# A change to a kernel

A Trainium2 kernel in raw Bass. Each change is traced through the code before it is run; then its result is given, and at the end why.

## The inputs

From the reference program:

~~~python
D_MODEL = 1024
BATCH = 1
SEQ = 256
DEPTH = 2
CTX_LEN = 256
GRID_W = 64
W_A = D_MODEL // 4
A_GROUPS = 4
A_CHUNK = 128
W_B = D_MODEL // 4
CONV_W = 3
HEAD_DIM = 64
W_C = D_MODEL // 2
N_HEADS = W_C // HEAD_DIM
N_KV = 2
WINDOW = 128
BLOCK = 128
MIX_WIDTH = W_A + W_B + W_C
ROPE_BASE = 10000.0
QUARTER = HEAD_DIM // 4
ATTN_SCALE = HEAD_DIM ** -0.5
EPS = 1e-6
SPLITS = (W_A, 2 * W_A, 2 * W_A + W_B, 2 * W_A + 2 * W_B, 2 * W_A + 3 * W_B,
          2 * W_A + 3 * W_B + W_C, 2 * W_A + 3 * W_B + W_C + N_KV * HEAD_DIM)
KV_START = 2 * W_A + 3 * W_B + W_C
IN_COLS = KV_START + 2 * N_KV * HEAD_DIM
N_EXPERTS = 16
N_GROUPS = 4
EXPERTS_PER_GROUP = N_EXPERTS // N_GROUPS
TOP_K = 2
D_EXPERT = 512
kernel_name = "hybrid_parallel_mixer_diffusion_trunk"
_drawn_inputs = setup_inputs
def setup_inputs(seed: int = 0) -> dict:
    key = jax.random.key(seed)
    ks = jax.random.split(key, 24)
    f32 = jnp.float32
    def nrm(k, shape, s):
        return jax.random.normal(k, shape, f32) * s
    return {
        "x": nrm(ks[0], (BATCH, SEQ, D_MODEL), 1.0),
        "c": nrm(ks[1], (BATCH, D_MODEL), 1.0),
        "ctx": nrm(ks[2], (BATCH, CTX_LEN, D_MODEL), 1.0),
        "c_ctx": nrm(ks[3], (D_MODEL,), 1.0),
        "w_mod": nrm(ks[4], (DEPTH, D_MODEL, 6 * D_MODEL), 0.5 * D_MODEL ** -0.5),
        "b_mod": nrm(ks[5], (DEPTH, 6 * D_MODEL), 0.02),
        "norm1_g": 1.0 + nrm(ks[6], (DEPTH, D_MODEL), 0.02),
        "norm2_g": 1.0 + nrm(ks[7], (DEPTH, D_MODEL), 0.02),
        "w_in": nrm(ks[8], (DEPTH, D_MODEL, IN_COLS), D_MODEL ** -0.5),
        "gmlp_g": 1.0 + nrm(ks[9], (DEPTH, W_A), 0.02),
        "w_s": nrm(ks[10], (DEPTH, A_GROUPS, A_CHUNK, A_CHUNK), A_CHUNK ** -0.5),
        "b_s": nrm(ks[11], (DEPTH, A_GROUPS, A_CHUNK), 0.02),
        "conv_w": nrm(ks[12], (DEPTH, CONV_W, W_B), CONV_W ** -0.5),
        "attn_sink": nrm(ks[13], (DEPTH, N_HEADS), 0.5),
        "w_out": nrm(ks[14], (DEPTH, MIX_WIDTH, D_MODEL), MIX_WIDTH ** -0.5),
        "router_w": nrm(ks[15], (D_MODEL, N_EXPERTS), D_MODEL ** -0.5),
        "router_b": nrm(ks[16], (N_EXPERTS,), 0.01),
        "w_gate": nrm(ks[17], (DEPTH, N_EXPERTS, D_MODEL, D_EXPERT), D_MODEL ** -0.5),
        "w_up": nrm(ks[18], (DEPTH, N_EXPERTS, D_MODEL, D_EXPERT), D_MODEL ** -0.5),
        "w_down": nrm(ks[19], (DEPTH, N_EXPERTS, D_EXPERT, D_MODEL), D_EXPERT ** -0.5),
        "final_g": 1.0 + nrm(ks[20], (D_MODEL,), 0.02),
    }
def setup_inputs(seed=0):
    import zlib
    import numpy as np
    out = dict(_drawn_inputs(seed))
    spreads = {}
    factors = {'gmlp_g': 6.049, 'b_s': 8.0, 'attn_sink': 21.756, 'final_g': 8.779}
    for name, (base, spread) in spreads.items():
        noise = np.random.default_rng([zlib.crc32(name.encode()), seed]).standard_normal(out[name].shape)
        drawn = base * np.exp(spread * noise) if base else spread * noise
        out[name] = __import__('jax').numpy.asarray(drawn.astype(out[name].dtype))
    for name, factor in factors.items():
        out[name] = (out[name] * factor).astype(out[name].dtype)
    return out
~~~

## The kernel

This version passes the check below. Parts that the changes do not touch are left out, as marked.

~~~python
from contextlib import ExitStack
import numpy as np
import concourse.bass as bass
from concourse import mybir
F32 = mybir.dt.float32
I32 = mybir.dt.int32
U32 = mybir.dt.uint32
ALU = mybir.AluOpType
ACT = mybir.ActivationFunctionType
AX = mybir.AxisListType.X
P = 128
MB = 1 << 20
# ... lines 13 to 15 left out
SLOTS = 32
RING = 3
MASKED = -1e30
C_ID, C_COS, C_SIN, C_MASK, C_FOLD, C_COUNT = 0, 128, 256, 384, 640, 656
C_PLACE = 788
C_RANK = 789
N_CONST = 805
# ... lines 23 to 36 left out
    ], axis=1).astype(np.float32)
# ... lines 38 to 43 left out
    before = (np.arange(n_experts)[None, :] < np.arange(n_experts + 1)[:, None]).reshape(1, -1)
    return np.concatenate([i < j, np.ones((P, P)), np.tile(before, (P, 1))], axis=1).astype(np.float32)
class Stage:
    def __init__(self, sem, total):
        self.sem, self.total = sem, total
    def at(self, layer, n):
        return layer * self.total + n
# ... lines 51 to 61 left out
        self.eng, self.sem, self.n = eng, sem, 0
# ... lines 63 to 66 left out
    def link(self, ins):
        self.eng.wait_ge(self.sem, self.inc(ins))
    def passed(self):
        self.eng.sem_inc(self.sem, 1)
        self.n += 1
def hybrid_trunk(nc, x, c, ctx, c_ctx, w_mod, b_mod, norm1_g, norm2_g, w_in, gmlp_g, w_s, b_s,
                 conv_w, attn_sink, w_out, router_w, router_b, w_gate, w_up, w_down, final_g,
                 consts, rconsts, out):
    DEPTH, D, _ = w_mod.shape
    KD = D // P
    W_A = gmlp_g.shape[1]
    A_GROUPS = w_s.shape[1]
# ... lines 79 to 81 left out
    W_C = NH * HD
# ... lines 83 to 89 left out
    NE = w_gate.shape[1]
    FE = w_gate.shape[3]
    KF = FE // P
    NX, NALL = 2, 4
    MODW = 6 * D
    NTILE = 2 * NALL * P // SLOTS + 2 * NE + 4
    AHEAD = P // SLOTS
    Q = D // AHEAD
    NP = 3 * DEPTH
    HK = KD // 2
    MH = D // 2
    FIRST = 4
# ... lines 102 to 107 stand in the diff
    with es:
        def sb(name, shape, dt=F32):
            return es.enter_context(nc.sbuf_tensor(name, shape, dt))
        def sem(name):
            return es.enter_context(nc.semaphore(name))
        def lsem(name):
# ... lines 114 to 120 stand in the diff
        ybuf = sb("conv_y", [P, D])
        vbuf = sb("gmlp_v", [P, D])
        qkbuf = sb("qk_tokens", [P, NALL * (W_C + 256) + NALL * P])
        qtbuf = sb("q_k_transposed", [P, 4096])
        cst = sb("consts_sb", [P, N_CONST])
        mrow = sb("modulation_sums", [P, MH])
        esum = sb("sink_minus_max", [P, NH])
        wst = sb("w_s_transposed", [P, A_GROUPS, P])
        bsb = sb("b_s_rows", [P, 2, P])
        rwb = sb("router_w_sb", [P, KD, NE])
        mt = sb("layer_columns", [P, 32])
# ... lines 132 to 144 left out
        posf = sb("slot_numbers_f", [P, 2, NALL])
        posi = sb("slot_numbers", [P, 2, NALL], I32)
        wtk = sb("gate_weights", [P, 2, NALL])
        tab = [mrow[0:1, 32 * l:32 * l + 32].bitcast(I32) for l in range(DEPTH)]
        order = mrow[0:1, 64:64 + NE].bitcast(I32)
        def slot(n, a=0, m=SLOT):
            return big[:, (n % RING) * SLOT + a:(n % RING) * SLOT + a + m]
# ... lines 152 to 225 left out
        def wmodbuf(m):
# ... lines 227 to 229 left out
            return big[:, a:a + 4 * D].rearrange("p (k n) -> p k n", k=2)
# ... lines 231 to 238 stand in the diff
            return slot(1, KD * (W_C + KV2) + 1024 * t, 1024)
# ... lines 240 to 247 left out
        rows = qtbuf[:, 0:P]
        ws_raw = qtbuf[:, P:P + 512].rearrange("p (h q) -> p h q", h=A_GROUPS)
# ... lines 250 to 253 left out
        probt = [qkbuf[:, i * 1024:(i + 1) * 1024].rearrange("p (r k q) -> p r k q", r=2, k=4) for i in range(2)]
        h2 = qtbuf[:, :].rearrange("p (t n) -> p t n", t=NALL)
        hrow = [qkbuf[:, (4 + i) * Q:(5 + i) * Q] for i in range(2)]
# ... lines 257 to 263 stand in the diff
        place_diag = qkbuf[:, 0:512]
        gate_diag = qkbuf[:, 1024:1536]
        hits = qkbuf[:, 1024:1536].rearrange("p (k t) -> p k t", k=2)
        slots_equal = qkbuf[:, 1024:1792].rearrange("p (k t s) -> p k t s", k=2, t=NALL)
        onehot = qkbuf[:, 640:704].rearrange("p (t s) -> p t s", t=NX)
        equal = qkbuf[:, 704:832].rearrange("p (k t s) -> p k t s", k=2, t=NX)
        ones = qkbuf[:, 832:960]
# ... lines 271 to 278 stand in the diff
            return ap.rearrange("p (j n) -> p j n", j=AHEAD)
        def pick_bank(T):
            return pb[(6, 7, 2, 3)[T]]
# ... lines 282 to 288 stand in the diff
        pb = [es.enter_context(nc.psum_tensor(f"bank{i}", [P, 512], F32)) for i in range(2)]
        sums = es.enter_context(nc.psum_tensor("bank2to5", [P, 2048], F32))
# ... lines 291 to 309 left out
        s_rowsp = Stage(sem('s_rows_turned'), 2)
        s_cols = Stage(sem('s_columns_w_s_sink'), 3)
# ... lines 312 to 361 left out
        s_tot = Stage(sem("s_tile_total"), 1)
        s_zeros = sem('s_zeros')
        s_hz = sem('s_hsort_zero')
        s_scat = Stage(sem("s_scatter"), 128)
        GATE, UP, DOWN = (0, 2), (1, 3), (4, 5)
        s_we = [[sem(f"s_expert_{r}_{i}") for i in range(6)] for r in range(RING)]
        def weights_at(l, r, use):
            return (l * len(range(r, NE, RING)) + use) * 16
# ... lines 370 to 373 left out
        s_gu = lsem('s_gateup')
# ... lines 375 to 377 left out
        s_d = lsem('s_down')
        s_y = lsem('s_y')
# ... lines 380 to 390 stand in the diff
        s_ylow = [sem(f"s_lower_rows_gathered_{t}") for t in range(NX)]
        s_ylowc = sem("s_last_rows_stored_then_lower_of_context")
        s_yup = [sem(f"s_upper_rows_gathered_{t}") for t in range(NALL)]
        s_yl = Stage(sem("s_ylow_scaled"), 2)
        s_comb = Stage(sem("s_combined"), 4)
# ... lines 396 to 401 left out
        s_yz = sem("s_ysort_rest")
        s_pl = sem("s_pool_chain")
        s_dv = sem("s_dve_chain")
# ... lines 405 to 431 left out
            return 4 * (pair + 1) if pair < SUMMED[0] else 4 * SUMMED[0] + pair - SUMMED[0] + 1
# ... lines 433 to 439 stand in the diff
            return sum(turned(n) for n in range(upto))
# ... lines 441 to 446 left out
        def tiles(l):
# ... lines 448 to 460 left out
        N_ROWS = MT_GMLP + 2
# ... lines 462 to 476 left out
        def _(sp):
# ... lines 478 to 567 left out
            for l in range(DEPTH):
# ... lines 569 to 614 left out
                if early:
                    sp.wait_ge(s_we[(l + 2) % RING][GATE[1]], weights_at(l, (l + 2) % RING, 1))
# ... lines 617 to 624 left out
# ... lines 625 to 631 stand in the diff
                if l + 1 < DEPTH:
                    for s in range(NT[l] // 2):
                        sp.dma_start(vbuf[:, :] if s == 0 else ybuf[:, :], mod_part(l, s, 5)).then_inc(s_g2.sem, 16)
                else:
                    for j in range(AHEAD):
                        sp.dma_start(g2q[j * SLOTS:(j + 1) * SLOTS, :],
                                     mod_d[l, 0, 5 * D + j * Q:5 * D + (j + 1) * Q].partition_broadcast(SLOTS)).then_inc(s_g2q, 16)
                    sp.dma_start(vbuf[:, :], final_g.partition_broadcast(P)).then_inc(s_fg, 16)
# ... lines 640 to 686 left out
        def _(pool):
# ... lines 688 to 701 left out
            for l in range(DEPTH):
# ... lines 703 to 718 left out
                if l == 0:
# ... lines 720 to 723 left out
# ... lines 724 to 730 stand in the diff
                    inv_root(st[:, 3, t:t + 1], st[:, 2, t:t + 1], D).then_inc(s_r2.sem, 1)
# ... lines 732 to 738 stand in the diff
                    pool.wait_ge(s_h2.sem, s_h2.at(l, NT[l]))
                    nc.gpsimd.memset(ysb[0], 0.0).then_inc(s_y[l], 1)
# ... lines 741 to 750 left out
                pool.wait_ge(s_tot.sem, s_tot.at(l, 1))
                pairs = pool.value_load(tab[l][0:1, NE + 1:NE + 2], min_val=NE - 2, max_val=NTILE // 2 - 4)
                with pool.Fori(0, pairs) as n:
                    for i in range(2):
                        pool.wait_ge(s_hT[l], n * 2 + (3 + i))
                        for q in range(AHEAD):
                            pool.dma_start(hrow[i][q * SLOTS:(q + 1) * SLOTS, :],
# ... lines 758 to 786 stand in the diff
                inv_root(st[:, 1, t:t + 1], st[:, 0, t:t + 1], D).then_inc(s_rf, 1)
        @block.scalar
        def _(act):
# ... lines 790 to 796 left out
            def columns1(l, t):
                act.wait_ge(s_ta.sem, s_ta.at(l, 2 * t + 1))
                bank, s = h1_bank(l, t, 0), t // NX
                if l == 0 and t < NX:
                    ins = nc.scalar.copy(ht(l)[:, 0:HK, t * P:(t + 1) * P], bank[:, :].rearrange("p (k t) -> p k t", k=HK))
                else:
                    for k in range(HK):
                        ins = nc.scalar.activation(ht(l)[:, k, t * P:(t + 1) * P], bank[:, k * P:(k + 1) * P], ACT.Identity,
                                                   scale=a1t[:, s, k:k + 1], bias=sht[:, s, k:k + 1])
                ins.then_inc(s_tA.sem, 1)
# ... lines 807 to 819 left out
            for l in range(DEPTH):
# ... lines 821 to 939 left out
                for n in range(1, 2 * NT[l]):
# ... lines 941 to 953 left out
                    if t >= 0:
                        act.wait_ge(s_ox.sem, s_ox.at(l, NT[l] + t + 1))
                        nc.scalar.activation(h2[:, t, :], xres[:, t, :], ACT.Square, accum_out=st[:, 2, t:t + 1]).then_inc(s_ss2.sem, 1)
# ... lines 957 to 959 left out
                def silu(T):
                    act.wait_ge(s_gu[l], T + 1)
# ... lines 962 to 976 stand in the diff
                        act.wait_ge(s_yd[i], stored * 64)
                    nc.scalar.copy(ysb[i], down_bank(l)[:, 0:Q]).then_inc(s_y[l], 1)
                    act.wait_ge(s_y[l], T + 2)
                    tile_rows = slice(T * SLOTS, (T + 1) * SLOTS) if isinstance(T, int) else bass.ds(T * SLOTS, SLOTS)
                    for q in range(AHEAD):
                        act.dma_start(ysort[tile_rows, q * Q:(q + 1) * Q], ysb[i][q * SLOTS:(q + 1) * SLOTS, :]).then_inc(s_yd[i], 16)
                silu(0)
                for T in range(1, AHEAD):
                    silu(T)
# ... lines 986 to 998 stand in the diff
                nc.scalar.activation(quarters_of(hr(l, t)), final_x(t), ACT.Square, accum_out=st[:, 0, t:t + 1]).then_inc(s_ssf, 1)
        @block.tensor
        def _(pe):
            pe.wait_ge(s_const, 16)
            pe.wait_ge(s_cvec, 32)
            pe.transpose(pb[0][:, 0:16], work(0, 9216, 128)[0:16, :], ident[0:16, 0:16]).then_inc(s_ctp, 1)
# ... lines 1005 to 1026 left out
            def turn_mod(pair):
                pe.wait_ge(s_mh, pair + 1)
                for b in range(MH // P):
                    mm = pe.transpose(mod_bank(pair)[:, b * P:(b + 1) * P], mrow[:, b * P:(b + 1) * P], ident)
# ... lines 1031 to 1043 stand in the diff
                    for hf in range(2):
                        if t >= 2:
                            copied = s_tA if hf == 0 else s_tV
# ... lines 1047 to 1058 left out
                if l == 0:
                    for t in range(NX):
                        turn_h1(t)
                    pe.wait_ge(s_sct, 1)
# ... lines 1063 to 1073 stand in the diff
                        pe.wait_ge(s_rope.sem, s_rope.at(l, t + 1))
# ... lines 1075 to 1110 left out
                for n, (kind, i, _) in enumerate(J):
# ... lines 1112 to 1126 left out
                            pe.wait_ge(s_pV.sem, s_pV.at(l, evacuated(J, user + 1, "V")))
# ... lines 1128 to 1145 left out
                        turn_h1(n + 1)
# ... lines 1147 to 1153 stand in the diff
                        modulate(CHUNK_JOBS[n])
# ... lines 1155 to 1180 left out
                        pe.wait_ge(s_ptV.sem, s_ptV.at(l, pt_done(l, i, "V")))
# ... lines 1182 to 1296 left out
                def start_sums(j):
# ... lines 1298 to 1304 stand in the diff
                pe.wait_ge(s_route.sem, s_route.at(l, 1))
# ... lines 1306 to 1313 left out
                def gate_up(T, n, use, first):
# ... lines 1315 to 1325 left out
                    mm.then_inc(s_gu[l], 1)
                def down(T, n, use, first):
                    pe.wait_ge(s_aT[l], T + 1)
                    pe.wait_ge(s_y[l], T + 1)
                    for k in range(KF):
                        if first and k % 2 == 0:
                            arrived(n, 4 + k // 2, use)
                        for g in range(4):
# ... lines 1334 to 1345 stand in the diff
                        if isinstance(T, int) and t == NX - 1:
                            pe.wait_ge(s_h2.sem, s_h2.at(l, NT[l]))
                        for j in range(AHEAD):
# ... lines 1349 to 1351 left out
                def add_to_sums(T, last):
                    pe.wait_ge(s_sp, T + 2)
                    pe.wait_ge(s_y[l], T + 2)
                    for t in range(NX):
                        for j in range(AHEAD):
                            mm = pe.matmul(pb[2 + j][:, t * Q:(t + 1) * Q], spread[32 * j:32 * j + 32, t * P:(t + 1) * P], ysb[0][32 * j:32 * j + 32, :],
# ... lines 1358 to 1365 stand in the diff
                    pick(0)
                    pe.wait_ge(s_route.sem, s_route.at(l, 2))
                    hi = first_tile_index(1)
# ... lines 1369 to 1371 left out
                    lo = 0
                    for e in range(NE):
# ... lines 1374 to 1378 left out
                        lo = hi
                        if e == 0:
                            pe.wait_ge(s_route.sem, s_route.at(l, TAB_AT[l]))
                        if e + 2 <= NE:
                            hi = first_tile_index(e + 2)
# ... lines 1384 to 1386 left out
                hi = first_tile_index(1)
# ... lines 1388 to 1400 left out
                pick_first(3)
# ... lines 1402 to 1414 stand in the diff
            link = dv.link
            V = nc.vector
            def rows1(l, t):
                dve.wait_ge(s_r1.sem, s_r1.at(l, t + 1))
                if t >= 2:
                    dve.wait_ge(s_ta.sem, s_ta.at(l, 2 * (t - 1)))
                V.tensor_scalar(hr(l, t % 2), xres[:, t, :], st[:, 1, t:t + 1], None, ALU.mult).then_inc(s_hr.sem, 1)
            def partial_sums(i):
# ... lines 1423 to 1437 left out
                        link(ins)
# ... lines 1439 to 1445 stand in the diff
                link(V.tensor_tensor(sht[:, :, :], modt[:, l, 0, :, :], both(MT_BIAS), ALU.add))
                V.scalar_tensor_tensor(out=a1t[:, :, :], in0=a1s[:, :, :], scalar=1.0, in1=both(MT_N1),
                                       op0=ALU.add, op1=ALU.mult).then_inc(s_cols.sem, 1)
# ... lines 1449 to 1455 stand in the diff
                bank, s = h1_bank(l, t, 1), t // NX
                if l == 0 and t < NX:
                    ins = V.tensor_copy(ht(l)[:, HK:KD, t * P:(t + 1) * P], bank[:, :].rearrange("p (k t) -> p k t", k=HK))
                else:
                    for k in range(HK):
                        kk = HK + k
                        ins = V.tensor_scalar(ht(l)[:, kk, t * P:(t + 1) * P], bank[:, k * P:(k + 1) * P],
                                              a1t[:, s, kk:kk + 1], sht[:, s, kk:kk + 1], ALU.mult, ALU.add)
# ... lines 1464 to 1478 stand in the diff
                    columns1(l + 1, t // 2)
# ... lines 1480 to 1489 stand in the diff
                if l == 0:
                    rows1(l, 0)
                    rows1(l, 1)
# ... lines 1493 to 1814 left out
                def one_hot():
                    link(V.tensor_tensor(equal, cst[:, C_COUNT + 1:C_COUNT + 1 + SLOTS].unsqueeze(1).unsqueeze(1).broadcast_to([P, 2, NX, SLOTS]),
                                         posf[:, :, 0:NX].unsqueeze(3).broadcast_to([P, 2, NX, SLOTS]), ALU.is_equal))
                    return V.tensor_tensor(onehot, equal[:, 0], equal[:, 1], ALU.add)
                if l + 1 == DEPTH:
# ... lines 1820 to 1826 stand in the diff
# ... lines 1827 to 1831 left out
                    choose(0, SLOTS)
                    V.tensor_scalar(posi[:, :, 0:T_], posf[:, :, 0:T_], -1.0, None, ALU.add).then_inc(s_slot.sem, 1)
# ... lines 1834 to 1845 stand in the diff
                V.tensor_reduce(wtk[:, 0, 0:T_], t3(gate), AX, ALU.add).then_inc(s_route.sem, 1)
                def first_rows(T):
                    dve.wait_ge(s_first.sem, s_first.at(l, T + 1))
                    V.transpose(hTe.rearrange("p (b s) -> p b s", b=KD), in_blocks(pick_bank(T)[:, 0:Q], KD)).then_inc(s_hT[l], 1)
                def turn_rows(i, loaded):
                    dve.wait_ge(s_hrow[i], loaded * 64)
                    V.transpose(hTe.rearrange("p (b s) -> p b s", b=KD), in_blocks(hrow[i], KD)).then_inc(s_hT[l], 1)
                def product(T):
                    dve.wait_ge(s_si[l], T + 1)
                    if l + 1 == DEPTH:
                        dve.wait_ge(s_sp, T + 1)
                    elif not isinstance(T, int) or T > 0:
# ... lines 1858 to 1863 stand in the diff
                                          in_blocks(ae[:, c * P:(c + 1) * P], KF))
                    ins.then_inc(s_aT[l], 1)
                def turn_picked(T):
                    dve.wait_ge(s_pk, T + 1)
                    V.transpose(hTe.rearrange("p (b s) -> p b s", b=KD), in_blocks(pb[6][:, 0:Q], KD)).then_inc(s_hT[l], 1)
# ... lines 1869 to 1876 left out
                if l + 1 == DEPTH:
# ... lines 1878 to 1891 stand in the diff
                        turn_a()
# ... lines 1893 to 1905 left out
                for T in range(AHEAD - 1):
                    dve.wait_ge(s_gu[l], T + 1)
                    first_rows(T + 1)
                    product(T)
                    if T > 0:
                        dve.wait_ge(s_d[l], T)
# ... lines 1912 to 1945 stand in the diff
# ... lines 1946 to 1965 left out
    for i, (shape, dtype) in enumerate(_OUTS):
# ... lines 1967 to 1972 left out
~~~

## The check

Each version is built for the chip and then run in the instruction-level simulator with its race detector on. The run must end, and the outputs must be finite and agree with the reference within bounds. A version can fail by a data race, a semaphore race, a deadlock, NaN or inf, wrong values, a read of memory that it has not written, or a refusal by the build. The simulator fills memory that was never written with NaN and refuses most reads of bytes that still belong to an earlier tile.

## Change 1, to the kernel above

~~~diff
--- before.py
+++ after.py
@@ -102,6 +102,8 @@
     SUMMED = (4, 5)
     LATE = 5
     NZ = NTILE * SLOTS // P
+    NLAST = 3
+    YZ = (2 * NE - NLAST) * SLOTS // P
     NT = [NALL if l < DEPTH - 1 else NX for l in range(DEPTH)]
     LEAST = [2 if n == NALL else 1 for n in NT]
     es = ExitStack()
@@ -114,7 +116,7 @@
             return [sem(f"{name}_{l}") for l in range(DEPTH)]
         mod_d = nc.dram_tensor("mod_rows", [DEPTH, 2, MODW], F32).ap()
         hsort = nc.dram_tensor("h_by_expert", [NTILE * SLOTS, D], F32).ap()
-        ysort = nc.dram_tensor("y_by_expert", [NTILE * SLOTS, D], F32).ap()
+        ysort = nc.dram_tensor("y_by_expert", [(NTILE + NLAST) * SLOTS, D], F32).ap()
         SLOT = 2 * KD * FE + KF * D
         big = sb("weight_ring", [P, RING * SLOT])
         xres = sb("residual", [P, NALL, D])
@@ -231,8 +233,10 @@
         def partial(pair):
             return big[:, 4096:6144] if pair == LATE else work(0, 10240, 2048)
         def ybuf2(t, k):
+            if t < NX:
+                return slot(1, 10240 + 1024 * t, 1024)
             if t == NALL - 1:
-                return qkbuf[:, 1536 + 1024 * k:2560 + 1024 * k]
+                return qtbuf[:, 3072:4096]
             a = 4096 + 1024 * (2 * t + k)
             return big[:, a:a + 1024]
         def ylow(t):
@@ -257,7 +261,7 @@
         hTe = qkbuf[:, 6 * Q:7 * Q]
         sg = qkbuf[2 * SLOTS:P, 7 * Q:8 * Q]
         ae = qkbuf[0:2 * SLOTS, 7 * Q:8 * Q]
-        ysb = [qkbuf[:, (8 + i) * Q:(9 + i) * Q] for i in range(2)]
+        ysb = [qkbuf[:, (8 + i) * Q:(9 + i) * Q] for i in range(2)] + [qkbuf[:, 640:640 + Q]]
         aTe = qkbuf[:, 2 * Q:2 * Q + P]
         picked = qkbuf[:, 0:2 * Q].rearrange("p (t s) -> p t s", t=NALL)
         zeros = qkbuf[:, 2560:3584]
@@ -271,8 +275,19 @@
         place_rows = qkbuf[:, 2304:2816].rearrange("p (k t) -> p k t", k=2)
         gate_rows = qkbuf[:, 2816:3328].rearrange("p (k t) -> p k t", k=2)
         spread = qkbuf[:, 3328:3584]
+        late_equal = qkbuf[:, 2560:2560 + 4 * NLAST * SLOTS].rearrange("p (k t s) -> p k t s", k=2, t=NX)
+        late_onehot = qkbuf[:, 0:2 * NLAST * SLOTS].rearrange("p (t s) -> p t s", t=NX)
+        late_spread = [qkbuf[:, 2560 + 256 * i:2816 + 256 * i] for i in range(NLAST)]
+        halves, late_from, late_by = (mrow[:, 448 + i:449 + i] for i in range(3))
+        late_pos = mrow[:, 456:456 + 2 * NALL].rearrange("p (k t) -> p k t", k=2)
+        late_moved = mrow[:, 464:464 + 2 * NX].rearrange("p (k t) -> p k t", k=2)
+        late_rows = mrow[:, 472:472 + 2 * NX].bitcast(I32).rearrange("p (k t) -> p k t", k=2)
         g2q = ybuf[:, 0:Q]
         place = mt[:, 30:31]
+        def late_turned(i):
+            return pb[6 + i // 2][:, (i % 2) * 256:(i % 2) * 256 + 256]
+        def late_tile(i):
+            return slice((NTILE + i) * SLOTS, (NTILE + i + 1) * SLOTS)
         def final_x(t):
             return sums[:, :].rearrange("p (j t n) -> p t j n", j=AHEAD, t=NX)[:, t]
         def quarters_of(ap):
@@ -282,7 +297,9 @@
         def gate_bank(l):
             return pb[0 if l + 1 < DEPTH else 1]
         def down_bank(l):
-            return pb[4 if l + 1 < DEPTH else 0]
+            return pb[1 if l + 1 < DEPTH else 0]
+        def small_bank(l, i):
+            return pb[2 + i if l == 0 else 6 + i]
         def in_blocks(ap, n):
             return ap.rearrange("p (i b) -> p b i", b=n)
         ident = cst[:, C_ID:C_ID + P]
@@ -380,11 +397,12 @@
         s_yd = [sem(f's_ystored_{i}') for i in range(2)]
         s_oh = sem('s_tile_onehot')
         s_pk = sem('s_tile_rows_picked')
-        s_diag = sem('s_diagonals')
-        s_bc, s_bcA = sem('s_token_rows'), sem('s_token_rows_copied')
+        s_diag = Stage(sem('s_last_onehot_then_diagonals'), 1)
+        s_bc = Stage(sem('s_last_onehot_turned_then_token_rows'), 3)
+        s_bcA = Stage(sem('s_last_spread_then_token_rows_copied'), 3)
         s_sp = sem('s_spread_matrix')
         s_sum = sem('s_tile_summed')
-        s_begun = sem('s_sums_begun')
+        s_begun = Stage(sem('s_last_tiles_summed_then_sums_begun'), 2)
         s_ch = sem('s_dve_tile_chain')
         s_g2q = sem('s_g2_quarters')
         s_g2 = Stage(sem("s_g2"), 32)
@@ -433,7 +451,7 @@
         def mod_bank(pair):
             return pb[pair if pair == 0 else 4 + pair % 2]
         def h1_bank(l, t, hf):
-            return pb[6 + hf] if l == 0 and t == NX else pb[4 + (2 * t + hf) % 4]
+            return pb[6 + hf] if l == 0 and t == NX else pb[4 + (2 * (t + l) + hf) % 4]
         def turned(pair):
             return pair % 3 == 0
         def n_turned(upto):
@@ -625,7 +643,7 @@
                 sp.wait_ge(s_lg.sem, s_lg.at(l, NT[l]))
                 load_expert(l, 2, l + 2, DOWN[1:])
                 if early:
-                    sp.wait_ge(s_begun, 1)
+                    sp.wait_ge(s_begun.sem, s_begun.at(l, 1))
                     sp.wait_ge(s_we[(l + 2) % RING][UP[0]], weights_at(l, (l + 2) % RING, 1))
                     load_expert(l, 2 + RING, l + 2 + RING, UP[:1])
                 sp.wait_ge(s_h2.sem, s_h2.at(l, NT[l]))
@@ -724,7 +742,7 @@
                     pool.wait_ge(s_zeros, 1)
                     for n in range(NZ):
                         pool.dma_start(hsort[n * P:(n + 1) * P, :], zeros).then_inc(s_hz, 16)
-                    for n in range(2 * NE * SLOTS // P, NZ):
+                    for n in range(YZ, NZ):
                         pool.dma_start(ysort[n * P:(n + 1) * P, :], zeros).then_inc(s_yz, 16)
                 for t in range(NT[l]):
                     pool.wait_ge(s_ss2.sem, s_ss2.at(l, t + 1))
@@ -732,7 +750,7 @@
                 if l == 0:
                     store_mod(LATE)
                     pool.wait_ge(s_hz, 16 * NZ)
-                    pool.wait_ge(s_yz, 16 * (NZ - 2 * NE * SLOTS // P))
+                    pool.wait_ge(s_yz, 16 * (NZ - YZ))
                 if l + 1 == DEPTH:
                     nc.gpsimd.memset(ones, 1.0)
                     nc.gpsimd.memset(spread, 0.0).then_inc(s_sp, 1)
@@ -758,29 +776,34 @@
                                            hsort[bass.ds((n * 2 + (AHEAD + i)) * SLOTS, SLOTS), q * Q:(q + 1) * Q]).then_inc(s_hrow[i], 16)
                 load_rows(pool, l + 1)
                 load_small(pool, l + 1)
+                def row_of(k, t):
+                    return posi[:, k, t:t + 1] if t < NX else late_rows[:, k, t - NX:t - NX + 1]
                 def gather_lower(t):
                     pool.indirect_dma_start(
                         out=ylow(t), out_offset=None, in_=ysort,
-                        in_offset=bass.IndirectOffsetOnAxis(ap=posi[:, 0, t:t + 1].bitcast(U32), axis=0)).then_inc(s_ylow[t] if t < NX else s_ylowc, 16)
+                        in_offset=bass.IndirectOffsetOnAxis(ap=row_of(0, t).bitcast(U32), axis=0)).then_inc(s_ylow[t] if t < NX else s_ylowc, 16)
                 def gather_upper(t):
                     pool.indirect_dma_start(
                         out=ybuf2(t, 1), out_offset=None, in_=ysort,
-                        in_offset=bass.IndirectOffsetOnAxis(ap=posi[:, 1, t:t + 1].bitcast(U32), axis=0)).then_inc(s_yup[t], 16)
-                pool.wait_ge(s_y[l], pairs * 2 + 5)
-                for q in range(2, AHEAD):
-                    pool.dma_start(ysort[bass.ds((pairs * 2 + 3) * SLOTS, SLOTS), q * Q:(q + 1) * Q], ysb[1][q * SLOTS:(q + 1) * SLOTS, :]).then_inc(s_ylowc, 16)
+                        in_offset=bass.IndirectOffsetOnAxis(ap=row_of(1, t).bitcast(U32), axis=0)).then_inc(s_yup[t], 16)
+                last = (NE - 1 + l) % RING
+                pool.wait_ge(s_we[last][3], weights_at(l, last, (NE - 1) // RING + 1))
                 for i in range(2):
-                    pool.wait_ge(s_yd[i], pairs * 64 + 64)
+                    pool.wait_ge(s_yd[i], pairs * 64 + (64 if i == 0 else 0))
                 pl.passed()
                 for t in range(NX):
                     gather_lower(t)
+                    gather_upper(t)
+                pool.wait_ge(s_y[l], pairs * 2 + 5)
+                pl.passed()
+                for q in range(2, AHEAD):
+                    pool.dma_start(ysort[late_tile(NLAST - 1), q * Q:(q + 1) * Q], ysb[2][q * SLOTS:(q + 1) * SLOTS, :]).then_inc(s_ylowc, 16)
                 for i in range(2):
                     pool.wait_ge(s_yd[i], pairs * 64 + (128 if i == 0 else 96))
                 pool.wait_ge(s_ylowc, 32)
                 pl.passed()
-                for t in range(NT[l]):
-                    if t >= NX:
-                        gather_lower(t)
+                for t in range(NX, NT[l]):
+                    gather_lower(t)
                     gather_upper(t)
             for t in range(NX):
                 pool.wait_ge(s_ssf, t + 1)
@@ -962,15 +985,15 @@
                     nc.scalar.activation(sg, gate_bank(l)[0:2 * SLOTS, 0:Q], ACT.Silu).then_inc(s_si[l], 1)
                 if l + 1 == DEPTH:
                     for i, row in enumerate((place_rows, gate_rows)):
-                        act.wait_ge(s_bc, i + 1)
-                        nc.scalar.copy(row, pb[7 if i == 0 else 0][:, :].rearrange("p (k t) -> p k t", k=2)).then_inc(s_bcA, 1)
+                        act.wait_ge(s_bc.sem, s_bc.at(l, i + 1))
+                        nc.scalar.copy(row, pb[7 if i == 0 else 0][:, :].rearrange("p (k t) -> p k t", k=2)).then_inc(s_bcA.sem, 1)
                     act.wait_ge(s_route.sem, s_route.at(l, TAB_AT[l]))
                     total = act.value_load(tab[l][0:1, NE:NE + 1], min_val=NE, max_val=NTILE - 8)
                     with act.Fori(0, total) as T:
                         silu(T)
                     continue
                 act.sem_inc(s_y[l], 1)
-                act.wait_ge(s_yz, 16 * (NZ - 2 * NE * SLOTS // P))
+                act.wait_ge(s_yz, 16 * (NZ - YZ))
                 def store_rows(T, i, stored):
                     act.wait_ge(s_d[l], T + 1)
                     if stored is not None:
@@ -986,13 +1009,27 @@
                     store_rows(T - 1, (T - 1) % 2, None if T < 3 else 1)
                 act.wait_ge(s_tot.sem, s_tot.at(l, 1))
                 pairs = act.value_load(tab[l][0:1, NE + 1:NE + 2], min_val=NE - 2, max_val=NTILE // 2 - 4)
-                with act.Fori(0, pairs) as n:
+                with act.Fori(0, pairs - 1) as n:
                     for i in range(2):
                         silu(n * 2 + (4 + i))
                         store_rows(n * 2 + (3 + i), 1 - i, n + (1 + i))
-                act.wait_ge(s_y[l], pairs * 2 + 5)
-                for q in range(2):
-                    act.dma_start(ysort[bass.ds((pairs * 2 + 3) * SLOTS, SLOTS), q * Q:(q + 1) * Q], ysb[1][q * SLOTS:(q + 1) * SLOTS, :]).then_inc(s_yd[1], 16)
+                for i in range(NLAST):
+                    act.wait_ge(s_bc.sem, s_bc.at(l, max(i + 1, 2)))
+                    nc.scalar.copy(late_spread[i], late_turned(i)).then_inc(s_bcA.sem, 1)
+                def store_late(i):
+                    buf = (1, 0, 2)[i]
+                    act.wait_ge(s_d[l], pairs * 2 + (2 + i))
+                    if i < 2:
+                        act.wait_ge(s_yd[buf], pairs * 64 + 64 * i)
+                    nc.scalar.copy(ysb[buf], down_bank(l)[:, 0:Q]).then_inc(s_y[l], 1)
+                    act.wait_ge(s_y[l], pairs * 2 + (3 + i))
+                    for q in range(AHEAD if i < 2 else 2):
+                        act.dma_start(ysort[late_tile(i), q * Q:(q + 1) * Q], ysb[buf][q * SLOTS:(q + 1) * SLOTS, :]).then_inc(s_yd[i % 2 ^ 1], 16)
+                silu(pairs * 2 + 2)
+                store_late(0)
+                silu(pairs * 2 + 3)
+                store_late(1)
+                store_late(2)
             l = DEPTH - 1
             for t in range(NX):
                 act.wait_ge(s_sum, total + 1)
@@ -1031,13 +1068,13 @@
                 mm.then_inc(s_modt, 1)
             for l in range(DEPTH):
                 J = proj_jobs(l)
-                def turn_small_rows():
+                def turn_small_rows(l):
                     pe.wait_ge(s_row.sem, s_row.at(l, 64))
-                    pe.transpose(pb[2][:, 0:N_ROWS], rows[0:N_ROWS, :], ident[0:N_ROWS, 0:N_ROWS]).then_inc(s_rowsp.sem, 1)
-                def turn_w_s():
+                    pe.transpose(small_bank(l, 0)[:, 0:N_ROWS], rows[0:N_ROWS, :], ident[0:N_ROWS, 0:N_ROWS]).then_inc(s_rowsp.sem, 1)
+                def turn_w_s(l):
                     pe.wait_ge(s_small.sem, s_small.at(l, 96))
                     for h in range(A_GROUPS):
-                        mm = pe.transpose(pb[3][:, h * P:(h + 1) * P], ws_raw[:, h, :], ident)
+                        mm = pe.transpose(small_bank(l, 1)[:, h * P:(h + 1) * P], ws_raw[:, h, :], ident)
                     mm.then_inc(s_rowsp.sem, 1)
                 def turn_h1(t):
                     pe.wait_ge(s_hr.sem, s_hr.at(l, t + 1))
@@ -1063,11 +1100,9 @@
                     for m in range(FIRST):
                         modulate(m)
                         if m == 0:
-                            turn_small_rows()
+                            turn_small_rows(0)
                     turn_mod(0)
                 else:
-                    turn_small_rows()
-                    turn_w_s()
                     turn_h1(0)
                 def turn_qk(t):
                     if t < NX:
@@ -1147,7 +1182,7 @@
                     if l == 0 and n < NX:
                         turn_h1(NX + n)
                     if l == 0 and n == 1:
-                        turn_w_s()
+                        turn_w_s(0)
                     if l == 0 and n in SUM_JOBS:
                         sum_partials(SUM_JOBS[n])
                     elif l == 0 and n in CHUNK_JOBS:
@@ -1298,7 +1333,7 @@
                     mm = pe.matmul(pb[2 + j][:, :].rearrange("p (t n) -> p t n", t=NX), ident, xres[:, 0:NX, j * Q:(j + 1) * Q],
                                    start=True, stop=False)
                     if j == AHEAD - 1:
-                        mm.then_inc(s_begun, 1)
+                        mm.then_inc(s_begun.sem, 1)
                 if l + 1 == DEPTH:
                     start_sums(0)
                     start_sums(1)
@@ -1334,12 +1369,29 @@
                             mm = pe.matmul(down_bank(l)[32 * g:32 * g + 32, 0:Q], aTe[:, k * SLOTS:(k + 1) * SLOTS],
                                            wdown(n)[:, k, g * Q:(g + 1) * Q], start=(k == 0), stop=(k == KF - 1), tile_position=(0, 32 * g))
                     mm.then_inc(s_d[l], 1)
+                def spread_last_tiles():
+                    pe.wait_ge(s_diag.sem, s_diag.at(l, 1))
+                    for i in range(NLAST):
+                        for t in range(NX):
+                            for j in range(AHEAD):
+                                mm = pe.matmul(late_turned(i)[32 * j:32 * j + 32, t * P:(t + 1) * P], late_onehot[:, t, i * SLOTS:(i + 1) * SLOTS], ident,
+                                               start=True, stop=True, tile_position=(0, 32 * j))
+                        mm.then_inc(s_bc.sem, 1)
+                def add_late(t, tiles):
+                    for i in tiles:
+                        pe.wait_ge(s_bcA.sem, s_bcA.at(l, i + 1))
+                        pe.wait_ge(s_y[l], hi + 1 if i == NLAST - 1 else hi)
+                        for j in range(AHEAD):
+                            mm = pe.matmul(pb[2 + j][:, t * Q:(t + 1) * Q], late_spread[i][32 * j:32 * j + 32, t * P:(t + 1) * P],
+                                           ysb[(1, 0, 2)[i]][32 * j:32 * j + 32, :], start=(i == 0), stop=(i == NLAST - 1), tile_position=(32 * j, 0))
+                    if i == NLAST - 1:
+                        mm.then_inc(s_begun.sem, 1)
                 def later_tiles(lo, hi, n, use):
                     with pe.Fori(lo + 1, hi) as T:
                         gate_up(T, n, use, False)
                         down(T - 1, n, use, True)
                 def first_tile_index(e):
-                    return pe.value_load(tab[l][0:1, e:e + 1], min_val=1, max_val=NTILE - 8)
+                    return pe.value_load(tab[l][0:1, e:e + 1], min_val=e, max_val=NTILE - 8)
                 def pick(T):
                     pe.wait_ge(s_oh, T + 1)
                     for t in range(NX):
@@ -1358,8 +1410,8 @@
                                            start=False, stop=last and t == NX - 1, tile_position=(32 * j, 0))
                     mm.then_inc(s_sum, 1)
                 def token_rows(i, diag):
-                    pe.wait_ge(s_diag, i + 1)
-                    pe.matmul(pb[7 if i == 0 else 0][:, :], ones, diag, start=True, stop=True).then_inc(s_bc, 1)
+                    pe.wait_ge(s_diag.sem, s_diag.at(l, i + 1))
+                    pe.matmul(pb[7 if i == 0 else 0][:, :], ones, diag, start=True, stop=True).then_inc(s_bc.sem, 1)
                 if l + 1 == DEPTH:
                     start_sums(2)
                     start_sums(3)
@@ -1402,13 +1454,20 @@
                 later_tiles(0, hi, l, 1)
                 for e in range(1, NE):
                     lo = hi
+                    if e == NE - 1:
+                        spread_last_tiles()
                     gate_up(lo, l + e, e // RING + 1, True)
                     if e == NE - 1:
                         pe.wait_ge(s_tot.sem, s_tot.at(l, 1))
                     hi = first_tile_index(e + 1)
                     down(lo - 1, l + e - 1, (e - 1) // RING + 1, False)
                     later_tiles(lo, hi, l + e, e // RING + 1)
+                add_late(0, range(NLAST - 1))
                 down(hi - 1, NE - 1 + l, (NE - 1) // RING + 1, False)
+                turn_small_rows(l + 1)
+                turn_w_s(l + 1)
+                add_late(0, range(NLAST - 1, NLAST))
+                add_late(1, range(NLAST))
         @block.vector
         def _(dve):
             dv = Tally(dve, s_dv)
@@ -1439,7 +1498,7 @@
                 ins.then_inc(s_acc, 1)
             def layer_columns(l):
                 dve.wait_ge(s_rowsp.sem, s_rowsp.at(l, 1))
-                link(V.tensor_copy(mt[:, 0:N_ROWS], pb[2][:, 0:N_ROWS]))
+                link(V.tensor_copy(mt[:, 0:N_ROWS], small_bank(l, 0)[:, 0:N_ROWS]))
                 both = lambda a: mt[:, a:a + KD].unsqueeze(1).broadcast_to([P, 2, KD])
                 dve.wait_ge(s_modtc, n_turned(1 if l == 0 else NP))
                 link(V.tensor_tensor(a1s[:, :, :], modt[:, l, 1, :, :], both(MT_BIAS + KD), ALU.add))
@@ -1449,7 +1508,7 @@
                 dve.wait_ge(s_cols.sem, s_cols.at(l, 1))
             def w_s_and_sink(l):
                 dve.wait_ge(s_rowsp.sem, s_rowsp.at(l, 2))
-                V.tensor_copy(wst[:, :, :], pb[3][:, :].rearrange("p (h q) -> p h q", h=A_GROUPS)).then_inc(s_cols.sem, 1)
+                V.tensor_copy(wst[:, :, :], small_bank(l, 1)[:, :].rearrange("p (h q) -> p h q", h=A_GROUPS)).then_inc(s_cols.sem, 1)
                 V.tensor_scalar(nsink[:, :], sinkb[:, :], -1.0, None, ALU.mult).then_inc(s_cols.sem, 1)
             def columns1(l, t):
                 dve.wait_ge(s_ta.sem, s_ta.at(l, 2 * t + 2))
@@ -1464,15 +1523,8 @@
                 ins.then_inc(s_tV.sem, 1)
             def combine(l, t):
                 lo, hi = ylow(t), ybuf2(t, 1)
-                g2 = vbuf[:, :] if t < NX else ybuf[:, :]
+                g2 = ybuf[:, :]
                 dve.wait_ge(s_yup[t], 16)
-                if t < NX:
-                    link(V.scalar_tensor_tensor(out=hi, in0=hi, scalar=wtk[:, 1, t:t + 1], in1=g2, op0=ALU.mult, op1=ALU.mult))
-                    if t % 2 == 1:
-                        columns1(l + 1, t // 2)
-                    V.tensor_tensor(xres[:, t, :], xres[:, t, :], hi, ALU.add).then_inc(s_comb.sem, 1)
-                    dve.wait_ge(s_comb.sem, s_comb.at(l, t + 1))
-                    return
                 dve.wait_ge(s_yl.sem, s_yl.at(l, t - NX + 1))
                 link(V.scalar_tensor_tensor(out=lo, in0=hi, scalar=wtk[:, 1, t:t + 1], in1=lo, op0=ALU.mult, op1=ALU.add))
                 if l + 1 < DEPTH and t % 2 == 1:
@@ -1480,10 +1532,30 @@
                 link(V.tensor_tensor(lo, lo, g2, ALU.mult))
                 V.tensor_tensor(xres[:, t, :], xres[:, t, :], lo, ALU.add).then_inc(s_comb.sem, 1)
                 dve.wait_ge(s_comb.sem, s_comb.at(l, t + 1))
-            def add_lower(l, t):
-                dve.wait_ge(s_ylow[t], 16)
-                link(V.scalar_tensor_tensor(out=ylow(t), in0=ylow(t), scalar=wtk[:, 0, t:t + 1], in1=vbuf[:, :], op0=ALU.mult, op1=ALU.mult))
-                link(V.tensor_tensor(xres[:, t, :], xres[:, t, :], ylow(t), ALU.add))
+            def add_gathered(k):
+                y = (ylow(0), ybuf2(0, 1))[k]
+                dve.wait_ge((s_ylow, s_yup)[k][0], 16)
+                link(V.scalar_tensor_tensor(out=y, in0=y, scalar=wtk[:, k, 0:1], in1=vbuf[:, :], op0=ALU.mult, op1=ALU.mult))
+                link(V.tensor_tensor(xres[:, 0, :], xres[:, 0, :], y, ALU.add))
+            def add_first_sums(l):
+                y = ybuf2(0, 1)
+                dve.wait_ge(s_begun.sem, s_begun.at(0, 1))
+                link(V.tensor_tensor(quarters_of(y), final_x(0), quarters_of(vbuf[:, :]), ALU.mult))
+                V.tensor_tensor(xres[:, 0, :], xres[:, 0, :], y, ALU.add).then_inc(s_comb.sem, 1)
+                dve.wait_ge(s_comb.sem, s_comb.at(l, 1))
+            def second_sums():
+                lo, hi = ylow(1), ybuf2(1, 1)
+                dve.wait_ge(s_begun.sem, s_begun.at(0, 2))
+                dve.wait_ge(s_yup[1], 16)
+                link(V.scalar_tensor_tensor(out=quarters_of(hi), in0=quarters_of(hi), scalar=wtk[:, 1, 1:2], in1=final_x(1), op0=ALU.mult, op1=ALU.add))
+                dve.wait_ge(s_ylow[1], 16)
+                link(V.scalar_tensor_tensor(out=hi, in0=lo, scalar=wtk[:, 0, 1:2], in1=hi, op0=ALU.mult, op1=ALU.add))
+            def add_second_sums(l):
+                hi = ybuf2(1, 1)
+                link(V.tensor_tensor(hi, hi, vbuf[:, :], ALU.mult))
+                columns1(l + 1, 0)
+                V.tensor_tensor(xres[:, 1, :], xres[:, 1, :], hi, ALU.add).then_inc(s_comb.sem, 1)
+                dve.wait_ge(s_comb.sem, s_comb.at(l, 2))
             for l in range(DEPTH):
                 J = proj_jobs(l)
                 N = NT[l] * P
@@ -1820,7 +1892,7 @@
                     one_hot().then_inc(s_oh, 1)
                     rows2(NT[l] - 1)
                     V.tensor_tensor(place_diag.rearrange("p (k t q) -> p k t q", k=2, t=NX), ident.unsqueeze(1).unsqueeze(1).broadcast_to([P, 2, NX, P]),
-                                    posf[:, :, 0:NX].unsqueeze(3).broadcast_to([P, 2, NX, P]), ALU.mult).then_inc(s_diag, 1)
+                                    posf[:, :, 0:NX].unsqueeze(3).broadcast_to([P, 2, NX, P]), ALU.mult).then_inc(s_diag.sem, 1)
                     V.tensor_copy(place, cst[:, C_PLACE:C_PLACE + 1])
                 else:
                     counts = cst[:, C_COUNT + 1:C_COUNT + 1 + P]
@@ -1834,12 +1906,12 @@
                     rows2(NT[l] - 1)
                     dve.wait_ge(s_slot.sem, s_slot.at(l, 1))
                     choose(SLOTS, P)
-                    twos, half_ = cmp_[0:1, 0:NTILE // 2], cmp_[0:1, 64:65]
-                    link(V.scalar_tensor_tensor(out=twos, in0=cst[0:1, C_COUNT:C_COUNT + NTILE // 2], scalar=2.0,
-                                                in1=start_[0:1, NE:NE + 1].broadcast_to([1, NTILE // 2]), op0=ALU.mult, op1=ALU.is_lt))
-                    link(V.tensor_reduce(half_, twos, AX, ALU.add))
-                    V.tensor_scalar(tab[l][0:1, NE + 1:NE + 2], half_, -2.0, None, ALU.add)
-                    V.tensor_scalar(tab[l][0:1, NE:NE + 1], half_, 2.0, None, ALU.mult).then_inc(s_tot.sem, 1)
+                    twos = cmp_[:, 0:NTILE // 2]
+                    link(V.scalar_tensor_tensor(out=twos, in0=cst[:, C_COUNT:C_COUNT + NTILE // 2], scalar=2.0,
+                                                in1=start_[:, NE:NE + 1].broadcast_to([P, NTILE // 2]), op0=ALU.mult, op1=ALU.is_lt))
+                    link(V.tensor_reduce(halves, twos, AX, ALU.add))
+                    V.tensor_scalar(tab[l][0:1, NE + 1:NE + 2], halves[0:1, :], -2.0, None, ALU.add)
+                    V.tensor_scalar(tab[l][0:1, NE:NE + 1], halves[0:1, :], 2.0, None, ALU.mult).then_inc(s_tot.sem, 1)
                 link(V.tensor_tensor(posm[:, 0:W], himask[:, 0:W], gate[:, 0:W], ALU.mult))
                 link(V.tensor_tensor(gate[:, 0:W], gate[:, 0:W], posm[:, 0:W], ALU.subtract))
                 link(V.tensor_reduce(wtk[:, 1, 0:T_], t3(posm), AX, ALU.add))
@@ -1858,6 +1930,21 @@
                         dve.wait_ge(s_aT[l], T)
                     V.tensor_tensor(ae, sg, gate_bank(l)[2 * SLOTS:P, 0:Q], ALU.mult).then_inc(s_a[l], 1)
                     dve.wait_ge(s_a[l], T + 1)
+                def last_tiles():
+                    link(V.tensor_scalar(late_from, halves, -2.0 * SLOTS, float(NLAST * SLOTS), ALU.mult, ALU.add))
+                    link(V.tensor_scalar(late_by, late_from, float(NTILE * SLOTS), None, ALU.add))
+                    link(V.tensor_scalar(late_pos, posf[:, :, 0:NALL], late_from, None, ALU.add))
+                    counts = cst[:, C_COUNT + 1:C_COUNT + 1 + NLAST * SLOTS]
+                    shape = [P, 2, NX, NLAST * SLOTS]
+                    dve.wait_ge(s_hz, 16 * NZ)
+                    dve.wait_ge(s_yz, 16 * (NZ - YZ))
+                    link(V.tensor_tensor(late_equal, counts.unsqueeze(1).unsqueeze(1).broadcast_to(shape),
+                                         late_pos[:, :, 0:NX].unsqueeze(3).broadcast_to(shape), ALU.is_equal))
+                    link(V.tensor_tensor(late_equal, late_equal, wtk[:, :, 0:NX].unsqueeze(3).broadcast_to(shape), ALU.mult))
+                    V.tensor_tensor(late_onehot, late_equal[:, 0], late_equal[:, 1], ALU.add).then_inc(s_diag.sem, 1)
+                    link(V.tensor_scalar(late_moved, late_pos[:, :, NX:NALL], 1.0, None, ALU.is_ge))
+                    link(V.scalar_tensor_tensor(out=late_moved, in0=late_moved, scalar=late_by, in1=posf[:, :, NX:NALL], op0=ALU.mult, op1=ALU.add))
+                    link(V.tensor_scalar(late_rows, late_moved, -1.0, None, ALU.add))
                 def turn_a():
                     for c in range(2):
                         ins = V.transpose(aTe[c * 2 * SLOTS:(c + 1) * 2 * SLOTS, :].rearrange("p (k s) -> p k s", k=KF),
@@ -1878,14 +1965,14 @@
                     dve.wait_ge(s_route.sem, s_route.at(l, WEIGHTS_AT[l]))
                     turn_picked(0)
                     V.tensor_tensor(gate_diag.rearrange("p (k t q) -> p k t q", k=2, t=NX), ident.unsqueeze(1).unsqueeze(1).broadcast_to([P, 2, NX, P]),
-                                    wtk[:, :, 0:NX].unsqueeze(3).broadcast_to([P, 2, NX, P]), ALU.mult).then_inc(s_diag, 1)
-                    dve.wait_ge(s_diag, 2)
+                                    wtk[:, :, 0:NX].unsqueeze(3).broadcast_to([P, 2, NX, P]), ALU.mult).then_inc(s_diag.sem, 1)
+                    dve.wait_ge(s_diag.sem, s_diag.at(l, 2))
                     next_one_hot(0)
                     first_tiles()
                     expert_order()
                     dve.wait_ge(s_route.sem, s_route.at(l, TAB_AT[l]))
                     total = dve.value_load(tab[l][0:1, NE:NE + 1], min_val=NE, max_val=NTILE - 8)
-                    dve.wait_ge(s_bcA, 2)
+                    dve.wait_ge(s_bcA.sem, s_bcA.at(l, 2))
                     dve.wait_ge(s_g2q, 16 * AHEAD)
                     with dve.Fori(0, total) as T:
                         product(T)
@@ -1912,34 +1999,39 @@
                     turn_a()
                 dve.wait_ge(s_tot.sem, s_tot.at(l, 1))
                 pairs = dve.value_load(tab[l][0:1, NE + 1:NE + 2], min_val=NE - 2, max_val=NTILE // 2 - 4)
-                with dve.Fori(0, pairs) as n:
+                last_tiles()
+                with dve.Fori(0, pairs - 1) as n:
                     for i in range(2):
                         dve.wait_ge(s_gu[l], n * 2 + (4 + i))
                         turn_rows(i, n + 1)
                         product(n * 2 + (3 + i))
                         dve.wait_ge(s_d[l], n * 2 + (3 + i))
                         turn_a()
+                for i in range(2):
+                    dve.wait_ge(s_gu[l], pairs * 2 + (2 + i))
+                    turn_rows(i, pairs)
+                    product(pairs * 2 + (1 + i))
+                    dve.wait_ge(s_d[l], pairs * 2 + (1 + i))
+                    turn_a()
+                dve.wait_ge(s_g2.sem, s_g2.at(l, 16 * (NT[l] // 2)))
+                add_gathered(0)
                 dve.wait_ge(s_gu[l], pairs * 2 + 4)
                 product(pairs * 2 + 3)
                 dve.wait_ge(s_d[l], pairs * 2 + 3)
                 turn_a()
-                if l + 1 < DEPTH:
-                    dve.wait_ge(s_d[l], pairs * 2 + 4)
-                    dve.wait_ge(s_yd[1], pairs * 64 + 64)
-                    V.tensor_copy(ysb[1], down_bank(l)[:, 0:Q]).then_inc(s_y[l], 1)
-                    layer_columns(l + 1)
-                    w_s_and_sink(l + 1)
-                dve.wait_ge(s_g2.sem, s_g2.at(l, 16 * (NT[l] // 2)))
-                add_lower(l, 0)
-                for t in range(NT[l]):
+                add_gathered(1)
+                layer_columns(l + 1)
+                add_first_sums(l)
+                w_s_and_sink(l + 1)
+                second_sums()
+                rows1(l + 1, 0)
+                add_second_sums(l)
+                rows1(l + 1, 1)
+                for t in range(NX, NT[l]):
                     combine(l, t)
-                    if t + 1 < NX:
-                        add_lower(l, t + 1)
-                    if l + 1 < DEPTH:
-                        rows1(l + 1, t)
-                if l + 1 < DEPTH:
-                    for t in range(2, NALL):
-                        columns1(l + 1, t)
+                    rows1(l + 1, t)
+                for t in range(2, NALL):
+                    columns1(l + 1, t)
             l = DEPTH - 1
             dve.wait_ge(s_fg, 16)
             for t in range(NX):
~~~

### Trace

1. The diff in order:
- Constants: `NLAST = 3`; `YZ = (2*16-3)*32//128 = 7`; `ysort` grows by 96 rows.
- Buffers: `ybuf2` moves to slot 1 at 10240 for t<2 and to `qtbuf[3072:4096]` for t=3. `ysb[2]` is `qkbuf[640:896]`. The `late_*` views lie in `qkbuf` and in `mrow` 448 to 475.
- Banks: layer 0 `down_bank` becomes pb[1], `small_bank(1, i)` is pb[6+i], and `h1_bank` rotates by `l`.
- Semaphores: `s_diag`, `s_bc`, `s_bcA` and `s_begun` become Stages of 1, 3, 3 and 2.
- Pool: zeroing starts at block 7; token gathers are issued earlier; context gathers use `late_rows`.
- ACT: one loop trip fewer, then three spread copies and three `store_late`.
- PE: `spread_last_tiles`, `add_late`, and the small transposes at the end of layer 0.
- DVE: `halves` on 128 partitions, `last_tiles`, a peeled last pair, and the new residual sequence.

2. Which tiles are late? halves = p+2, so the total is 2p+4. ACT stores 0, 1, 2 up front, then p-1 trips store 3 to 2p. Late tiles are 2p+1, 2p+2, 2p+3. With p ≥ 14 the first late tile is at least 29, row 928. Zeroing from row 896 covers every such row, and ACT waits `s_yz` before storing tile 28. Token gathers of late rows therefore find zeros.

3. Row arithmetic: `late_from` = -64(p+2)+96 = -64p-32. The one-based position of row (2p+1)*32 is 64p+33, which becomes 1, matching `C_COUNT + 1`. For context, adding `late_by` gives 68*32+1, minus one gives row 2176, `late_tile(0)`. Values are exact in fp32. The addressing agrees.

4. Store counts. After the loop `s_yd[0]` = 64p+64 and `s_yd[1]` = 64p, exactly Pool's first waits. `i % 2 ^ 1` gives 1, 0, 1, so the ends are 64p+128 and 64p+64+32 = 64p+96. Pool waits for those totals. `store_late(0)` reuses `ysb[1]` after `s_yd[1] >= 64p`; `store_late(1)` reuses `ysb[0]` after 64p+64. The two Pool quarter stores give 32 on `s_ylowc`, waited before its next increments. A wait below a full count is absent.

5. `s_y[0]`: one from `act.sem_inc`, then tile T makes it T+2. `add_late` wants hi = 2p+4 for i<2 (tile 2p+2 copied) and 2p+5 for i=2. The final `down(hi-1)` wants T+1 = 2p+4. No cycle: DVE's `product(2p+3)` depends on `s_gu` and the `s_g2` and gather waits, and Pool's early gathers need only `s_yd` and an already issued expert load.

6. Stage numbers. Layer 0 gives `s_diag` 1, `s_bc` 3, `s_bcA` 3, `s_begun` 2. Layer 1 waits start at 2, 4, 4, 3. Each agrees with its increments.

7. `qkbuf` overlap. `late_equal` 2560:2944 overwrites `zeros`; DVE waits `s_hz` and `s_yz` in full. `late_spread` 2560:3328 is written after PE passed `s_diag`, hence after `late_equal` was read. `late_onehot` 0:192 lies on `picked`, already consumed by the first four tiles. `aTe` is 512:640 and `ysb[2]` starts at 640: disjoint.

8. Do PE row tiles collide among themselves? In `add_late`, row tile j writes pb[2+j], one bank each. In `spread_last_tiles`, the 32j outputs are column tiles with the full K of 128. The start flag for t=0 clears bits of the bank, i=1 and i=2 accumulate, and only then does t=1 start. The sums are right.

9. Can ACT read pb[6] while PE writes its other half? `late_turned(0)` and `(1)` share pb[6]. ACT waits `s_bc.at(l, max(i + 1, 2))`, so both halves are complete. pb[7] carries only i=2. Later `turn_w_s(1)` writes pb[7]; the third ACT copy precedes the `store_late` copies on the same queue, and PE has waited `s_y` for those. That closes it.

10. The same question for banks 2 to 5. `add_late(0, range(NLAST - 1, NLAST))` ends with the first increment of `s_begun`. The next PE line is `add_late(1, range(NLAST))`, writing `pb[2 + j][:, 256:512]`. Its waits are `s_bcA` ≤ 3 and `s_y` ≤ hi+1, all already met by the preceding call. DVE runs `dve.wait_ge(s_begun.sem, s_begun.at(0, 1))` and then reads `final_x(0)`, columns 0:256 of pb[2..5], all 128 partitions.

11. Does anything order that read against the t=1 matmuls? DVE waits for value 1 only, and value 2 is waited for in `second_sums`, later. PE waits for no `s_comb` or other DVE increment between. The bytes are disjoint, but the bank and quadrants are the same. The Trainium skill's PSUM page says a TensorE write and a VectorE read in the same bank and quadrant at once collide even at disjoint columns, and that guarding must be by bank. Twelve short matmuls may finish before DVE arrives, but that is timing, not a wait. The suspicion stands.

12. Next layer: `turn_h1(0)` of layer 1 writes pb[6], pb[7] after `rows1(l+1,0)`, which follows both small copies on DVE. `turn_h1(1)` writes pb[4], pb[5] after `rows1(l+1,1)`, after `second_sums`. Both are ordered.

13. The early gather into slot 1 at 10240 overlays expert 13's down weights. Tiles to 2p are finished; only if experts 14 and 15 occupied just two tiles would expert 13 still be in use. `LEAST[0]` = 2 gives every expert at least two tiles, so that cannot happen. The load order in SP is left out.

14. `cmp_` and `start_` on 128 partitions: their definitions are left out; `rconsts` holds tiled rows and a ones matrix, which fits full-partition values.

15. Forecast: counts, rows and accumulation hold. The fault to be met is the unordered bank sharing between `add_first_sums` on VectorE and `add_late(1, ...)` on TensorE in banks 2 to 5. It should be reported as a race if the detector works by bank and order; if it works by bytes or by actual timing, the version would pass.

Verdict before the run: it fails with a data race (chance of passing: 32 in 100).

### Result

The version failed with a data race.

~~~text
PsumBankConflict: PSUM bank conflict (core 0): DVE READ(bank2to5) and the earlier PE WRITE(bank2to5) both use PSUM bank 2, partitions 0-31, and nothing orders them: the earlier instruction is PE instruction #2798 and engine DVE is only synchronized with PE instructions through #2789.
Prior Instruction I-5086 :  PE Matmult wait:S[s_y_0]>=R[PE_tmp_5065] out=[dt.float32@bank2to5_set+256:[[2048, 128], [1, 256]]] in=[dt.float32@qk_tokens_set+640:[[3584, 32], [1, 256]], dt.float32@qk_tokens_set+3200:[[3584, 32], [1, 128]]] start_tensor_calc=False stop_tensor_calc=True tile_size=(32, 128) tile_position=(0, 0) 
Current Instruction I-7909 : DVE TensorTensor wait:S[s_last_tiles_summed_then_sums_begun]>=1 out=[dt.float32@weight_ring_set+22528:[[36864, 128], [1, 1024]]] in=[dt.float32@bank2to5_set:[[2048, 128], [512, 4], [1, 256]], dt.float32@gmlp_v_set:[[1024, 128], [1, 1024]]] op=AluOpType.mult  update:S[s_dve_chain]++1
~~~

## Trying a fix

Steps 10 and 11 found this. PE #2789 is the first `s_begun` increment. #2798, the ninth matmul of `add_late(1, range(NLAST))`, writes column 256 of bank 2 while DVE I-7909 reads `final_x(0)` after count 1. The read must wait for count 2; `second_sums` already does.

~~~diff
--- before.py
+++ after.py
@@ -1540,5 +1540,5 @@
             def add_first_sums(l):
                 y = ybuf2(0, 1)
-                dve.wait_ge(s_begun.sem, s_begun.at(0, 1))
+                dve.wait_ge(s_begun.sem, s_begun.at(0, 2))
                 link(V.tensor_tensor(quarters_of(y), final_x(0), quarters_of(vbuf[:, :]), ALU.mult))
                 V.tensor_tensor(xres[:, 0, :], xres[:, 0, :], y, ALU.add).then_inc(s_comb.sem, 1)
~~~

Count 2 is raised by the last matmul into banks 2 to 5, so both token sums are read after every late write. No cycle arises: PE needs only the late spreads, `s_y` and the small loads before it, none of which depends on this read. Counts stay as they were. The remaining risk is a second race that this one hid, in the early gathers over slot 1 or the buffers of the next layer, whose definitions are left out. Chance of passing: 79 in 100.

The patched version passed the check.

The pass confirms that waiting for count 2 removes the reported conflict; the patched version was not run on a chip. It cures the fault: every t=1 matmul is now ordered before the read of `final_x(0)`. Given up is the overlap of that multiply with those matmuls. "The read must wait for count 2" is too strong: a PE wait before `add_late(1, range(NLAST))` for the completed read would also serve. The try's list of what PE needs is short: `down(hi - 1, ...)` also waits for `s_aT[l]`, which DVE raises in the `turn_a()` before `add_first_sums(l)`, so there is still no cycle.

## Why change 1 failed

The deciding rule is the Trainium skill's PSUM page, which the message applies: a TensorE write and a VectorE read at once in one bank and quadrant collide even at disjoint columns, raise an error and mostly corrupt the read. Before the change these residual lines took both expert rows from SBUF through `ylow` and `ybuf2`, so no layer 0 sum was read from PSUM there. On a chip the result would be harmed whenever the two overlap in time; how often they do was not measured.

The trace in hindsight. The trace's forecast was right, and for the reported cause. Steps 10 and 11 decided it. One number in step 6 is false: the only layer 1 wait on `s_bcA` is `s_bcA.at(l, 2)`, which is 5, not 4; it still agrees with the increments, so the step's conclusion stands.

Step 15's doubt, whether the checker goes by bank or by bytes, is settled: by bank and partitions. Step 13 rests on left-out load order, step 14 on left-out definitions, and "already issued expert load" in step 5 on left-out SP lines.

Steps 2 and 4 did not test the early token gathers' source range, the whole of `ysort`, against the late stores. The patched version keeps that range and passed. Step 13's overlay remains in it too.

To carry over. When a new accumulation is split into column halves of one PSUM bank and another engine reads the first half early, check for a wait that orders that read against the second half's matmuls, either before them or after them. Disjoint columns do not protect it.
